# A change to a kernel

A Trainium2 kernel in raw Bass. Each change is traced through the code before it is run; then its result is given, and at the end why.

## The inputs

From the reference program:

~~~python
D_MODEL = 1024
BATCH = 1
SEQ = 256
DEPTH = 1
HEAD_DIM = 64
RWKV_HEADS = 12
RWKV_WIDTH = RWKV_HEADS * HEAD_DIM
DECAY_LORA = 64
ICLR_LORA = 64
GATE_LORA = 128
ATTN_GROUPS = ((128, 1), (512, 4), (2048, 16))
HEADS_PER_GROUP = 4
ATTN_HEADS = HEADS_PER_GROUP * len(ATTN_GROUPS)
ATTN_WIDTH = ATTN_HEADS * HEAD_DIM
ATTN_OUT_WIDTH = HEADS_PER_GROUP * HEAD_DIM
ATTN_BLOCK = 128
ROPE_THETA = 10000.0
D_FF = -(-8 * D_MODEL // (3 * 256)) * 256
SHIFT_WIDTH = 3 * RWKV_WIDTH + DECAY_LORA + ICLR_LORA + GATE_LORA
IN_WIDTH = SHIFT_WIDTH + 3 * ATTN_WIDTH + 2 * D_MODEL
NORM_EPS = 1e-6
GN_EPS = 64e-5
DEPTH_2 = 2
N_META = 16
BLOCK = 128
N_PAD = BLOCK - N_META
FOX_HEADS = 8
FOX_HEAD_DIM = D_MODEL // 16
FOX_WIDTH = FOX_HEADS * FOX_HEAD_DIM
GLA_HEADS = 4
GLA_WIDTH = D_MODEL // 2
GLA_DV = GLA_WIDTH // GLA_HEADS
GLA_DK = GLA_DV // 2
GLA_KWIDTH = GLA_HEADS * GLA_DK
GLA_GATE_RANK = 16
GLA_GATE_TEMP = 16.0
D_FF_2 = ((8 * D_MODEL // 3 + 127) // 128) * 128
def setup_inputs(seed=0):
    out = dict(first_inputs(seed))
    for name, value in second_inputs(seed + 1).items():
        if name != "x":
            out[name + "_2"] = value
    return out
def setup_inputs(seed=0):
    import zlib
    import numpy as np
    out = dict(_drawn_inputs(seed))
    spreads = {}
    factors = {'w2': 8.0,
     'lnx_b': 4.845,
     'g_gla_out_2': 11.777,
     'g_post_ffn1_2': 3.055,
     'g_pre_ffn2_2': 4.045,
     'g_post_ffn2_2': 5.836,
     'b_f_2': 46.968,
     'g_post_mix_2': 3.161}
    for name, (base, spread) in spreads.items():
        noise = np.random.default_rng([zlib.crc32(name.encode()), seed]).standard_normal(out[name].shape)
        drawn = base * np.exp(spread * noise) if base else spread * noise
        out[name] = __import__('jax').numpy.asarray(drawn.astype(out[name].dtype))
    for name, factor in factors.items():
        out[name] = (out[name] * factor).astype(out[name].dtype)
    return out
~~~

## The kernel

This version passes the check below. Parts that the changes do not touch are left out, as marked.

~~~python
from contextlib import ExitStack
import numpy as np
import concourse.bass as bass
from concourse import mybir
F32 = mybir.dt.float32
F32R = mybir.dt.float32r
ALU = mybir.AluOpType
ACT = mybir.ActivationFunctionType
AX = mybir.AxisListType.X
P = 128
D = 1024
KT = D // P
SEQ = 256
META = 16
TOK = META + SEQ
HD = 64
EPS = 1e-6
NEG = -1e30
RW = 768
RT = RW // P
SHIFT_TILES = 20
GN_EPS = 64e-5
DECAY = float(np.exp(-0.5))
CHUNK = 64
NCH = SEQ // CHUNK
FF = 2816
FT = FF // P
GROUPS = ((128, 1), (512, 4), (2048, 16))
LAYERS = 2
FOX_PAIRS = 4
# ... lines 31 to 36 stand in the diff
ADA_LAST = 24 - ADA_PRELOADED
ADA_K = 16
IN1, AB, OUT, GU, DOWN = 27, 8, 4, 22, 8
assert ADA_LAST == IN1 // 2
SINGLES, IN2 = 3, 19
IN2_GATES = 8
M_AB1 = IN1
M_OUT1 = M_AB1 + AB
M_GU1 = M_OUT1 + OUT
M_DOWN1 = M_GU1 + GU
M_LAYER = M_DOWN1 + DOWN
L_GUA, L_DOWNA = 0, GU
L_SINGLE = GU + DOWN
L_IN = L_SINGLE + SINGLES
L_AB = L_IN + IN2
L_OUT = L_AB + AB
L_GUB = L_OUT + OUT
L_DOWNB = L_GUB + GU
L_PANELS = L_DOWNB + DOWN
assert L_PANELS % 2 == 0
T_R, T_K, T_V, T_WA, T_G = 0, 6, 12, 18, 19
T_FQ, T_FK, T_FV, T_GQ, T_GK, T_GV, T_GR, T_GA, T_GB = 0, 4, 8, 12, 14, 16, 20, 24, 32
def vector_table():
    at, cols = {}, 0
    for name, n in (("c", 8), ("b_ada", 48), ("g_pre_mix", 8), ("g_post_mix", 8), ("mu", 20), ("w0", 6), ("a0", 6),
                    ("k_k", 6), ("k_a", 6), ("r_k", 6), ("lnx_w", 6), ("lnx_b", 6), ("g_pre_ffn", 8),
                    ("g_post_ffn", 8)):
        at[name] = (cols, n)
        cols += n
    first = cols
    for name, n in (("pre1", 8), ("post1", 8), ("pre_mix", 8), ("post_mix", 8), ("pre2", 8), ("post2", 8),
                    ("b_alpha", 2), ("b_f", 1), ("g_gla", 4)):
        at[name] = (cols, n)
        cols += n
    per_layer = cols - first
    return at, cols + per_layer * (LAYERS - 1), per_layer
VEC, VEC_COLS, VEC_LAYER = vector_table()
CONST = {}
_at = 0
for _name, _n in (("ident", 128), ("rot", 128), ("mask_att", 768), ("mask_fox", 272), ("up_strict", 64),
                  ("lo_strict", 64), ("up_incl", 64), ("i2", 64), ("pair_ones", 128),
                  ("cos", 256), ("sin", 256), ("gla_mask", 68), ("eye8", 8)):
    CONST[_name] = (_at, _n)
    _at += _n
CONST_COLS = _at
def constants():
    c = np.zeros((P, CONST_COLS), np.float32)
    def put(name, a):
        at, n = CONST[name]
        c[:a.shape[0], at:at + n] = a.reshape(a.shape[0], n)
    i = np.arange(P)
    put("ident", np.eye(P))
    rot = np.zeros((P, P))
    for m in range(P):
        h, o = divmod(m, HD)
        if o < HD // 2:
            rot[h * HD + o + HD // 2, m] = -1.0
        else:
            rot[h * HD + o - HD // 2, m] = 1.0
    put("rot", rot)
    q, k = i[:, None], i[None, :]
    masks = np.zeros((P, 3, 2, P))
    for g, (window, dil) in enumerate(GROUPS):
        before, diag = q + P - k, q - k
        masks[:, g, 0] = np.where((before % dil == 0) & (before <= window), 0.0, NEG)
        masks[:, g, 1] = np.where((diag % dil == 0) & (diag >= 0) & (diag <= window), 0.0, NEG)
    put("mask_att", masks)
    put("mask_fox", np.concatenate([np.zeros((P, 144)), np.where(q >= k, 0.0, NEG)], 1))
    same = (q // CHUNK) == (k // CHUNK)
    s, t = (i % CHUNK)[:, None], np.arange(CHUNK)[None, :]
    put("up_strict", np.where(s < t, 1.0, 0.0))
    put("lo_strict", np.where(s > t, 1.0, 0.0))
    put("up_incl", np.where(s <= t, 1.0, 0.0))
    put("i2", np.where(s == t, 1.0, 0.0))
    put("pair_ones", np.where(same, 1.0, 0.0))
    half = HD // 2
    inv = (10000.0 ** (-np.arange(half, dtype=np.float32) / half)).astype(np.float32)
    ang = np.arange(SEQ, dtype=np.float32)[None, :] * inv[i % half][:, None]
    put("cos", np.cos(ang))
    put("sin", np.sin(ang))
    g = np.arange(GLA_C)
    put("gla_mask", np.where(g[:, None] <= g[None, :], 1.0, 0.0))
    put("eye8", np.eye(8))
# ... lines 120 to 143 left out
def allocate(k, nc, ctx):
# ... lines 145 to 155 left out
    def chain(start, *items):
        out = []
        for name, shape, *dt in items:
            t, start = at(name, shape, dt[0] if dt else F32, offset=start)
            out.append(t)
        return out, start
# ... lines 162 to 165 left out
    k.const = fixed("const", [P, CONST_COLS])
# ... lines 167 to 170 left out
    norm_at = where[0]
    k.sq = fixed("sq", [P, 2, TOK])
    k.sq_post = fixed("sq_post", [P, 4, TOK])
    k.upd = fixed("upd", [P, 2, TOK])
    norm_end = where[0]
    k.mean_ones = fixed("mean_ones", [P, P])
    k.mod = fixed("mod", [P, 48])
    k.fold = fixed("fold", [P, 4, KT])
    k.csil = fixed("csil", [P, KT])
    k.eps = fixed("eps", [P, 2])
    h_at = where[0]
    k.h_hi = fixed("h_hi", [P, KT, TOK], F32R)
    k.h_lo = fixed("h_lo", [P, KT, TOK], F32R)
    k.f = fixed("f", [P, KT, TOK])
    h_end = where[0]
    arena = where[0]
    top = 229344
    (k.a_hi, k.a_lo, k.sig, k.t_ff, k.a_ff), end = chain(
        arena, ("a_hi", [P, FT, TOK], F32R), ("a_lo", [P, FT, TOK], F32R), ("sig", [P, 2, TOK]),
        ("t_ff", [P, 2, TOK]), ("a_ff", [P, 2, TOK]))
    assert end <= top, end
    (k.p_in, k.gates, k.c1), qkv_at = chain(
        arena, ("p_in", [P, SHIFT_TILES, SEQ + 1]), ("gates", [P, 16, SEQ]), ("c1", [P, RT, SEQ]))
    (k.qkv,), late = chain(qkv_at, ("qkv", [P, 18, SEQ]))
    ada_at = top - 4 * ADA_PRELOADED * ADA_K * P
    (k.ada_first,), end = chain(ada_at, ("ada_first", [P, ADA_PRELOADED, ADA_K * P]))
    k.ada_slot = k.ada_first[:, ADA_FIRST, :]
    assert h_end - 4 * KT * TOK <= ada_at and late <= ada_at + 4 * ADA_FIRST * ADA_K * P
    (k.qs, k.kz), end = chain(h_at, ("qs", [P, 3, SEQ]), ("kz", [P, 3, 2, SEQ]),)
    (k.vs, k.vz, k.s_att), end = chain(
        end, ("vs", [P, 3, SEQ]), ("vz", [P, 3, 2, 2, P]), ("s_att", [P, 2, 3, SEQ]))
    (k.rt1, k.rt2), _ = chain(norm_at, ("rt1", [P, 2, SEQ]), ("rt2", [P, 2, SEQ]))
    assert end <= h_end, (end, h_end)
    (k.p_att, k.pt_att, k.st_att), att_end = chain(
        late, ("p_att", [P, 2, 3, SEQ]), ("pt_att", [P, 2, 6, P]), ("st_att", [P, 2, 4]))
    assert att_end <= late + 4 * 2 * RT * SEQ + 96
    (k.bon, k.gate, k.tmp), end = chain(
        qkv_at, ("bon", [P, RT, SEQ]), ("gate", [P, RT, SEQ]), ("tmp", [P, RT, SEQ]))
    assert end <= late
    (k.beta, k.kap), rest = chain(late, ("beta", [P, RT, SEQ]), ("kap", [P, RT, SEQ]))
    (k.sw, k.kk, k.reset, k.w2p, k.a2p), end2 = chain(
        h_at, ("sw", [P, RT, SEQ]), ("kk", [P, RT, SEQ]), ("reset", [P, SEQ]), ("w2p", [P, RW]), ("a2p", [P, RW]))
    (k.g2,), end2 = chain(end2, ("g2", [P, RW]))
    assert end2 <= h_end
    (k.pc, k.yb_keep), rest = chain(rest, ("pc", [P, RT, NCH]), ("yb_keep", [P, 2, SEQ]))
    bd = [P, NCH, P]
    st = [P, NCH, CHUNK]
    names = (("al_bd", bd), ("be_bd", bd), ("ka_bd", bd), ("v_bd", bd), ("xr", bd), ("x_st", st),
             ("x_bd", bd), ("xt_bd", bd), ("rt_bd", bd), ("akt_bd", bd))
    place = h_at
    made = {}
    for name, shape in names:
        (made[name],), place = chain(place, (name, shape))
    assert place <= h_end, (place, h_end)
    h_place = place
    place = rest
    for name, shape in (("qbt", st), ("qkt", st), ("au", bd), ("bet_bd", bd), ("bet_st", st), ("kat_bd", bd),
                        ("vt_bd", bd)):
        (made[name],), place = chain(place, (name, shape))
    assert place <= top, (place, top)
    place = qkv_at + 2 * 4 * RT * SEQ
    for name, shape in (("w_bd", bd), ("u_bd", bd), ("f_st", st), ("n_st", st)):
        (made[name],), place = chain(place, (name, shape))
    assert place <= late, (place, late)
    place = norm_at
    for name, shape in (("vt_st", st), ("u_st", st), ("m_bd", bd), ("s_st", [P, CHUNK]), ("s_bd", [P, 3, P])):
        (made[name],), place = chain(place, (name, shape))
    assert place <= norm_end - 4 * (RT * 32 + SEQ), (place, norm_end)
    place = 16512 + 4 * 2 * FT * P
    second = {}
    for name, t in made.items():
        (second[name],), place = chain(place, (name + "_2nd", list(t.shape)))
    assert place <= 16512 + 4 * 6 * FT * P, place
    k.m = (made, second)
    (k.sel, k.per_head), end = chain(norm_end - 4 * (RT * 32 + SEQ), ("sel", [P, RT * 32]), ("per_head", [32, SEQ]))
    (k.spread,), _ = chain(h_end - 4 * RT * P, ("spread", [32, RT * P]))
    assert end2 <= h_end - 4 * RT * P and h_place <= h_end - 4 * RT * P
    (k.y1_hi, k.y1_lo), end = chain(arena, ("y1_hi", [P, KT, SEQ], F32R), ("y1_lo", [P, KT, SEQ], F32R))
    assert end <= arena + 4 * SHIFT_TILES * (SEQ + 1)
    (k.p2, k.y_hi, k.y_lo), mix_at = chain(
        arena, ("p2", [P, 40, TOK]), ("y_hi", [P, KT, TOK], F32R), ("y_lo", [P, KT, TOK], F32R))
    (k.small, k.wal, k.gcum), end = chain(mix_at, ("small", [P, TOK]), ("wal", [P, 256]), ("gcum", [P, 2, TOK]))
    (k.gst, k.cum, k.lf), end = chain(end, ("gst", [P, 2, 3, GLA_N]), ("cum", [P, TOK]), ("lf", [P, TOK]))
# ... lines 254 to 265 stand in the diff
        k.mix_rest, ("fstat", [P, 2, 4]), ("fy", [P, 2, TOK]))
    assert end <= top
    k.g = ({}, {})
    place, place2, place3 = h_at, norm_at, k.mix_rest
    for s in range(2):
        for name, shape in (("kz", [P, 2, TOK]), ("vt", [GLA_C, GLA_N, 2, P]), ("kt", [GLA_C, GLA_N, P]),
                            ("state", [P, P]), ("scaled", [P, 3, 2, P])):
            (k.g[s][name],), place = chain(place, (f"gla_{name}{s}", shape))
        for name, shape in (("at", [GLA_C, GLA_N, 2, GLA_C]), ("o", [P, 2, TOK])):
            (k.g[s][name],), place2 = chain(place2, (f"gla_{name}{s}", shape))
        (k.g[s]["sq"],), place3 = chain(place3, (f"gla_sq{s}", [P, 2, TOK]))
    assert place <= h_end and place2 <= norm_end and place3 <= gr_at, (place, h_end, place2, norm_end, place3, gr_at)
    k.acc = ctx.enter_context(nc.psum_tensor("acc", [P, 4, 512], F32))
    k.mb = ctx.enter_context(nc.psum_tensor("mb", [P, 4, 512], F32))
    k.stat = k.mb[:, 3, 0:TOK]
def semaphores(k, sem):
    k.landed = (sem("landed0"), sem("landed1"))
    k.ada_first_landed = [sem(f"ada_first_landed{i}") for i in range(ADA_PRELOADED)]
    k.ada_landed = sem("ada_landed")
    k.ada_products = sem("ada_products")
    k.ada_done = sem("ada_done")
    k.hi_ready = sem("hi_ready")
    k.lo_ready = sem("lo_ready")
    k.panel_done = sem("panel_done")
    k.acc_free = sem("acc_free")
    k.x_loaded = sem("x_loaded")
    k.vec_loaded = sem("vec_loaded")
    k.lora_loaded = sem("lora_loaded")
    k.const_loaded = sem("const_loaded")
    k.const_ready = sem("const_ready")
    k.csig = sem("csig")
    k.stored = sem("stored")
    k.sq_ready = sem("sq_ready")
    k.sq_used = sem("sq_used")
    k.sq_post_ready = sem("sq_post_ready")
    k.sums_ready = sem("sums_ready")
    k.stat_done = sem("stat_done")
    k.root_ready = sem("root_ready")
    k.n_ready = sem("n_ready")
    k.hh_ready = sem("hh_ready")
    k.hl_ready = sem("hl_ready")
    k.x_ready = sem("x_ready")
    k.sig_ready = sem("sig_ready")
    k.ah_ready = sem("ah_ready")
    k.al_ready = sem("al_ready")
    k.stage = sem("stage")
    k.pin_ready = sem("pin_ready")
    k.gla_zero = sem("gla_zero")
    k.gates_ready = sem("gates_ready")
    k.merged = sem("merged")
    k.yh_ready = sem("yh_ready")
    k.yl_ready = sem("yl_ready")
    k.t_ready = sem("t_ready")
    k.rot_done = sem("rot_done")
    k.q_copied = sem("q_copied")
    k.att_ready = sem("att_ready")
    k.v_tok = sem("v_tok")
    k.v_evac = sem("v_evac")
    k.scored = sem("scored")
    k.masked = sem("masked")
    k.p_ready = sem("p_ready")
    k.p_norm = sem("p_norm")
    k.p_tr = sem("p_tr")
    k.pt_ready = sem("pt_ready")
    k.pv_done = sem("pv_done")
    k.pv_evac = sem("pv_evac")
    k.wg_ready = sem("wg_ready")
    k.lora_mm = sem("lora_mm")
    k.lora_evac = sem("lora_evac")
    k.kk_sq = sem("kk_sq")
    k.kk_sum = sem("kk_sum")
    k.kk_root = sem("kk_root")
    k.kk_inv = sem("kk_inv")
    k.kk_spread = sem("kk_spread")
    k.gn_inv = sem("gn_inv")
    k.gn_spread = sem("gn_spread")
    k.gn_norm = sem("gn_norm")
    k.gn_affine = sem("gn_affine")
    k.c_ready = sem("c_ready")
    k.exp_ready = sem("exp_ready")
# ... lines 346 to 412 left out
def const(k, name, rows=slice(0, P)):
    at, n = CONST[name]
    return k.const[rows, at:at + n]
def vec(k, name, t=0, layer=None, n=1, rows=slice(0, P)):
# ... lines 417 to 443 left out
def program_sync(k, sp, d):
    W = slice(META, TOK)
# ... lines 446 to 479 left out
def split_lo(k, dve, p, size):
    dve.wait_ge(k.hi_ready, p.count(1))
    k.nc.vector.tensor_tensor(k.w_lo[:, p.par, 0:size * P], k.land[:, p.par, 0:size * P],
                              k.w_hi[:, p.par, 0:size * P].bitcast(F32), ALU.subtract).then_inc(k.lo_ready, 1)
# ... lines 484 to 489 left out
def tile_mm(k, out, par, tile, hi, lo, start, stop):
    c = slice(tile * P, (tile + 1) * P)
    mm = k.nc.tensor.matmul
    mm(out, k.w_hi[:, par, c], hi, start=start, stop=False)
    mm(out, k.w_hi[:, par, c], lo, start=False, stop=False)
    return mm(out, k.w_lo[:, par, c], hi, start=False, stop=stop)
# ... lines 496 to 532 left out
def pe_ada(k, pe, n, slot):
    pe.wait_ge(k.ada_products, n + 1)
    for o in range(2):
        for s in range(2):
            last = k.nc.tensor.matmul(k.mb[:, 2, bass.ds(n * 2 + o, 1)],
                                      k.sq_post[:, 2 * slot + s, o * P:(o + 1) * P],
                                      k.mean_ones[:, 0:1], start=s == 0, stop=s == 1)
    last.then_inc(k.ada_done, 1)
def dve_mod(k, dve, first, n):
    k.nc.vector.scalar_tensor_tensor(k.mod[:, first:first + n], k.mb[:, 2, first:first + n], float(D),
# ... lines 543 to 577 left out
def pe_stat(k, pe, i, W):
    pe.wait_ge(k.sums_ready, i + 1)
    k.nc.tensor.matmul(k.mb[:, 3, 0:W.stop - W.start], k.mean_ones[:, :], k.ssum[:, W],
# ... lines 581 to 613 left out
def dve_pre_apply(k, dve, i, W, gain, shift=None):
# ... lines 615 to 619 left out
    for t in range(KT):
# ... lines 621 to 626 left out
        if shift is None:
            r = v.tensor_tensor(k.h_lo[:, t, W], k.f[:, t, W], hh, ALU.subtract)
        else:
            r = v.scalar_tensor_tensor(k.h_lo[:, t, W], k.f[:, t, W], shift(t), hh, ALU.add, ALU.subtract)
        r.then_inc(k.hl_ready, 1)
def pe_pre(k, pe, i, W):
    for t in range(KT):
        pe.wait_ge(k.sq_ready, i * KT + (t + 1))
        k.nc.tensor.matmul(k.mb[:, 3, 0:W.stop - W.start], k.mean_ones[:, :], k.sq[:, t % 2, W],
# ... lines 636 to 685 left out
def dve_gate_up(k, dve, i, start, W, nxt, loop=0):
    n = W.stop - W.start
    v = k.nc.vector
    def one(t, p, ahead_size):
# ... lines 690 to 698 left out
        v.tensor_tensor(k.a_lo[:, a, W].rearrange("p a n -> p (a n)"), k.a_ff[:, p.par, W],
                        k.a_hi[:, a, W].rearrange("p a n -> p (a n)").bitcast(F32),
                        ALU.subtract).then_inc(k.al_ready, 1)
# ... lines 702 to 734 left out
def dve_merge(k, dve, i, start, n, ga, gb, W, nxt, loop=0):
    v = k.nc.vector
    def one(t, p, ahead_size):
# ... lines 738 to 747 left out
        v.tensor_tensor(k.h_lo[:, a, W].rearrange("p a n -> p (a n)"), k.sq_post[:, p.par, 0:n],
                        k.h_hi[:, a, W].rearrange("p a n -> p (a n)").bitcast(F32),
                        ALU.subtract).then_inc(k.yl_ready, 1)
# ... lines 751 to 758 left out
def tile(a, i, cols=slice(None), rows=slice(0, P)):
    return a[rows, bass.ds(i, 1), cols].rearrange("p a n -> p (a n)")
def over(a, n, axis=1):
    return a.unsqueeze(axis).broadcast_to([a.shape[0], n, a.shape[1]])
HALVES = (slice(0, HD), slice(HD, P))
# ... lines 764 to 773 left out
def pe_att(k, pe):
    nc = k.nc
    ident = const(k, "ident")
    with pe.Fori(0, 2) as hp:
        pe.wait_ge(k.pv_evac, hp + 1)
        for g in range(3):
            for b in range(2):
                last = nc.tensor.matmul(k.mb[:, g, b * SEQ:(b + 1) * SEQ], const(k, "rot"),
# ... lines 782 to 859 left out
def dve_att(k, dve):
    v = k.nc.vector
    mask = const(k, "mask_att").rearrange("p (g n) -> p g n", g=3)
    dve.wait_ge(k.gates_ready, 1)
    with dve.Fori(0, 2) as hp:
        dve.drain()
        dve.wait_ge(k.rot_done, hp + 1)
        for g in range(3):
            for b in range(2):
                rt1, rt2 = k.rt1[:, b, :], k.rt2[:, b, :]
                v.tensor_tensor(rt1, tile(k.qkv, hp + (b * 6 + 2 * g)), const(k, "cos"), ALU.mult)
                v.tensor_tensor(rt2, k.mb[:, g, b * SEQ:(b + 1) * SEQ], const(k, "sin"), ALU.mult)
# ... lines 872 to 878 left out
        for qb in range(2):
            n = (qb + 1) * P
            cols = slice((1 - qb) * P, 2 * P)
            for h in range(2):
                bank = (k.mb, k.acc)[h]
                dve.wait_ge(k.scored, hp * 4 + (2 * qb + h + 1))
                v.scalar_tensor_tensor(k.s_att[:, h, 0:2, 0:n],
                                       bank[:, 1, :].rearrange("p (g n) -> p g n", g=2)[:, :, 0:n], HD ** -0.5,
                                       mask[:, 0:2, cols], ALU.mult, ALU.add)
                v.scalar_tensor_tensor(k.s_att[:, h, 2, 0:n], bank[:, 2, 0:n], HD ** -0.5, mask[:, 2, cols],
# ... lines 889 to 900 left out
def pool_shift(k, pool):
    g = k.nc.gpsimd
    with pool.Fori(0, SHIFT_TILES // 2) as i:
        pool.wait_ge(k.pin_ready, i + 1)
        two = bass.ds(i * 2, 2)
        g.tensor_tensor(k.c1[:, 0:2, :], k.p_in[:, two, 0:SEQ], k.p_in[:, two, 1:SEQ + 1], ALU.subtract)
        pool.drain()
        mu = k.vec[:, bass.ds(i * 2 + VEC["mu"][0], 2)].unsqueeze(2).broadcast_to([P, 2, SEQ])
# ... lines 909 to 923 left out
def pe_pair_sums(k, pe, ready, src, done):
    pe.wait_ge(ready, 1)
    s = src[:, :, :].rearrange("p t n -> p (t n)")
    for b in range(3):
        last = k.nc.tensor.matmul(k.mb[:, b, :], const(k, "pair_ones"), s[:, b * 512:(b + 1) * 512],
# ... lines 929 to 944 left out
def pe_rwkv_prep(k, pe):
    mm = k.nc.tensor.matmul
    x = slice(1, SEQ + 1)
# ... lines 948 to 950 left out
    for c in range(RT):
        b, cols = 2 * (c % 2), slice(c * P, (c + 1) * P)
# ... lines 953 to 960 left out
def act_rwkv_prep(k, act):
    a = k.nc.scalar.activation
    x = slice(1, SEQ + 1)
# ... lines 964 to 966 left out
    a(k.p_in[0:HD, T_WA, x], k.p_in[0:HD, T_WA, x], ACT.Tanh)
# ... lines 968 to 982 left out
def dve_rwkv_prep(k, dve):
    v = k.nc.vector
    x = slice(1, SEQ + 1)
# ... lines 986 to 999 left out
    tt(sw, c1, sw, ALU.subtract).then_inc(k.c_ready, 1)
# ... lines 1001 to 1039 left out
def pool_rwkv_pairs(k, pool):
    with pool.Fori(0, RT // 2) as j:
        for s in STREAMS:
            pair = j * 2 + s
            pool.wait_ge(k.tok_mm, nth(j, 4, 3, s))
            x = slice(1, SEQ + 1)
# ... lines 1046 to 1050 left out
ROUNDS = 6
def pe_rwkv_pairs(k, pe):
    nc = k.nc
    mm = nc.tensor.matmul
    ident = const(k, "ident")
    half = CHUNK
    banks = (k.mb, k.acc)
    def c_(c, n=P):
        return slice(c * n, (c + 1) * n)
    with pe.Fori(0, RT // 2) as j:
# ... lines 1061 to 1086 left out
        for r in range(ROUNDS):
            for s in STREAMS:
# ... lines 1089 to 1094 left out
                for c in range(NCH):
                    if r < ROUNDS - 1:
                        mm(bank[:, 0, c_(c, half)], m["xt_bd"][:, c, :], m["x_st"][:, c, :], start=True, stop=True)
                    lo = half if r == ROUNDS - 1 else 0
                    hi = half if r == 0 else P
                    last = mm(bank[:, 1, c * P + lo:c * P + hi], m["x_bd"][:, c, :], m["xr"][:, c, lo:hi],
# ... lines 1101 to 1139 left out
def act_rwkv_pairs(k, act):
# ... lines 1141 to 1154 left out
    with act.Fori(0, RT // 2) as j:
        for s in STREAMS:
            m, pair = k.m[s], j * 2 + s
            act.wait_ge(k.tok_mm, nth(j, 4, 3, s))
            for h, rows in enumerate(HALVES):
                a(m["ka_bd"][rows, :, HALVES[h]], chunks(tile(k.kap, pair, rows=rows)), ACT.Copy)
                last = a(m["v_bd"][rows, :, HALVES[h]], chunks(tile(k.p_in, pair + T_V, slice(1, SEQ + 1), rows)),
# ... lines 1162 to 1191 left out
def dve_rwkv_pairs(k, dve):
# ... lines 1193 to 1195 left out
    ui, us, ls, i2 = (const(k, n) for n in ("up_incl", "up_strict", "lo_strict", "i2"))
# ... lines 1197 to 1206 left out
    with dve.Fori(0, RT // 2) as j:
        for s in STREAMS:
            m = k.m[s]
            dve.wait_ge(k.gram, nth(j, 1, 0, s))
            stt(m["xr"][:, :, 0:half], blocks(s, 0, P)[:, :, half:P], -1.0, over(us, NCH), ALU.mult, ALU.mult)
            stt(m["x_st"][:, :, :], blocks(s, 2, half), -1.0, over(ls, NCH), ALU.mult, ALU.mult)
            tt(m["qbt"][:, :, :], blocks(s, 0, P)[:, :, 0:half], over(ui, NCH), ALU.mult)
            tt(m["qkt"][:, :, :], blocks(s, 1, P)[:, :, 0:half], over(ui, NCH), ALU.mult)
            for h, rows in enumerate(HALVES):
                last = tt(m["akt_bd"][rows, :, HALVES[h]], blocks(s, 1, P)[rows, :, half:P], over(us[rows], NCH),
# ... lines 1217 to 1219 left out
        for s in STREAMS:
            m = k.m[s]
            tt(m["xr"][:, :, half:P], m["xr"][:, :, 0:half], over(i2, NCH), ALU.add)
# ... lines 1223 to 1257 left out
        for s in STREAMS:
            m, pair = k.m[s], j * 2 + s
            dve.wait_ge(k.mfn_mm, nth(j, 1, 0, s))
            for h, rows in enumerate(HALVES):
                tt(m["m_bd"][rows, 0:NCH - 1, HALVES[h]], blocks(s, 0, half)[rows, 0:NCH - 1],
                   over(i2[rows], NCH - 1), ALU.add)
            tt(m["f_st"][:, :, :], blocks(s, 1, half), chunks(tile(k.p_in, pair + T_R, slice(1, SEQ + 1))),
# ... lines 1265 to 1289 left out
def act_rwkv_out(k, act):
# ... lines 1291 to 1294 left out
    a(k.per_head[:, :], k.acc[0:32, 3, 0:SEQ], ACT.Sqrt, bias=k.eps[0:32, 1:2],
      scale=1.0 / HD).then_inc(k.gn_root, 1)
# ... lines 1297 to 1303 left out
def dve_rwkv_out(k, dve):
# ... lines 1305 to 1311 left out
    v.scalar_tensor_tensor(flat3, k.mb[:, 0:3, :], -1.0 / HD, flat3, ALU.mult, ALU.add)
    dve.drain()
    tt(k.tmp[:, :, :], c1, c1, ALU.mult).then_inc(k.gn_sq, 1)
    dve.wait_ge(k.gn_root, 1)
    v.reciprocal(k.per_head[:, :], k.per_head[:, :]).then_inc(k.gn_inv, 1)
    dve.wait_ge(k.gn_spread, 1)
    c4 = c1.rearrange("p (b t) n -> p b t n", b=3)
    tt(c4, c4, three_banks(k.acc), ALU.mult).then_inc(k.gn_norm, 1)
    dve.wait_ge(k.gn_affine, 1)
    tt(c1, c1, k.bon[:, :, :], ALU.add)
    dve.drain()
    tt(c1, c1, k.gate[:, :, :], ALU.mult)
    dve.drain().then_inc(k.gn_root, 1)
    dve.wait_ge(k.gn_root, 3)
    tt(k.y1_lo[:, 0:RT, :], c1, k.y1_hi[:, 0:RT, :].bitcast(F32), ALU.subtract)
    tt(k.y1_lo[:, RT:KT, :], k.yb_keep[:, :, :], k.y1_hi[:, RT:KT, :].bitcast(F32), ALU.subtract)
    dve.drain()
FF_ROWS = slice(32, 40)
def pe_gates2(k, pe, l):
    pe.wait_ge(k.dec_in, l * 16 + 16)
    for t in range(2):
        last = k.nc.tensor.matmul(k.mb[:, t, 0:TOK], k.wal[:, t * P:(t + 1) * P], k.small[:, :], start=True, stop=True)
    last.then_inc(k.dec_mm, 1)
def act_gates2_step(k, act, l, step):
    a = k.nc.scalar.activation
    s = 1.0 / 16.0
    if step == 0:
        a(k.lf[0:8, :], k.small[FF_ROWS, :], ACT.Abs, bias=vec(k, "b_f", layer=l, rows=FF_ROWS))
        act.wait_ge(k.dec_mm, l + 1)
        for t in range(2):
            a(k.e1[:, t, :], k.mb[:, t, 0:TOK], ACT.Abs, bias=vec(k, "b_alpha", t, l))
        act.drain().then_inc(k.dec_abs, 1)
    elif step == 1:
        a(k.lf[0:8, :], k.lf[0:8, :], ACT.Exp, scale=-1.0)
        a(k.e1[:, :, :], k.e1[:, :, :], ACT.Exp, scale=-1.0)
        act.drain()
    elif step == 2:
        a(k.lf[0:8, :], k.lf[0:8, :], ACT.Ln, bias=1.0)
        a(k.e1[:, :, :], k.e1[:, :, :], ACT.Ln, bias=1.0).then_inc(k.dec_exp, 1)
    elif step == 3:
        a(k.gr_[:, :, :], k.p2[:, T_GR:T_GR + 4, :], ACT.Sigmoid)
    elif step == 6:
        act.wait_ge(k.gz_ready, l + 1)
        a(k.e1[:, :, :], k.e2[:, :, :], ACT.Exp, scale=s)
        a(k.gst[:, :, :, :], k.gst[:, :, :, :], ACT.Exp, scale=s)
        act.drain()
        a(k.e2[:, :, :], k.e2[:, :, :], ACT.Exp, scale=-s).then_inc(k.gexp_ready, 1)
def dve_gates2_step(k, dve, l, step):
    v = k.nc.vector
    if step == 1:
        v.tensor_scalar(k.cum[0:8, :], k.small[FF_ROWS, :], vec(k, "b_f", layer=l, rows=FF_ROWS), 0.0, ALU.add,
                        ALU.min)
        dve.wait_ge(k.dec_abs, l + 1)
        for t in range(2):
            v.tensor_scalar(k.gcum[:, t, :], k.mb[:, t, 0:TOK], vec(k, "b_alpha", t, l), 0.0, ALU.add, ALU.min)
        v.memset(k.e2[:, :, :], 1.0)
        dve.drain()
    elif step == 3:
        dve.wait_ge(k.dec_exp, l + 1)
        v.tensor_tensor(k.lf[0:8, :], k.cum[0:8, :], k.lf[0:8, :], ALU.subtract)
        v.tensor_tensor(k.e1[:, :, :], k.gcum[:, :, :], k.e1[:, :, :], ALU.subtract)
        dve.drain()
        v.tensor_tensor_scan(k.cum[0:8, :], k.e2[0:8, 0, :], k.lf[0:8, :], 0.0, ALU.mult, ALU.add)
        dve.drain()
        v.memset(k.e2[:, :, 0:TOK:GLA_C], 0.0)
        dve.drain()
    elif step == 4:
        for t in range(2):
            v.tensor_tensor_scan(k.gcum[:, t, :], k.e2[:, t, :], k.e1[:, t, :], 0.0, ALU.mult, ALU.add)
        dve.drain()
    elif step == 5:
        for t in range(2):
            g = k.gcum[:, t, :].rearrange("p (n c) -> p n c", n=GLA_N)
            mid = g[:, :, GLA_C // 2:GLA_C // 2 + 1]
            v.tensor_tensor(k.e2[:, t, :].rearrange("p (n c) -> p n c", n=GLA_N), g,
                            mid.broadcast_to([P, GLA_N, GLA_C]), ALU.subtract)
            v.tensor_copy(k.gst[:, t, 0, :], mid.rearrange("p n c -> p (n c)"))
            v.tensor_copy(k.gst[:, t, 1, :], g[:, :, GLA_C - 1:GLA_C].rearrange("p n c -> p (n c)"))
            v.tensor_tensor(k.gst[:, t, 2, :], g[:, :, GLA_C - 1:GLA_C].rearrange("p n c -> p (n c)"),
                            mid.rearrange("p n c -> p (n c)"), ALU.subtract)
# ... lines 1392 to 1401 stand in the diff
        v.scalar_tensor_tensor(q, q, HD ** -0.5, k.e1[:, :, :], ALU.mult, ALU.mult)
        v.tensor_tensor(kk, kk, k.e2[:, :, :], ALU.mult)
def act_branch_gates(k, act, l, start, loop):
    def one(i, p, ahead_size):
        ahead(split_hi, k, act, p, ahead_size, IN_K)
        if i == 0:
            act.wait_ge(k.acc_free, p.count(2))
        act.wait_ge(k.panel_done, p.count(3))
        at = T_GA + 2 * i
        k.nc.scalar.activation(k.p2[:, at:at + 2, :], k.acc[:, 2 * p.par:2 * p.par + 2, 0:TOK],
                               ACT.Sigmoid).then_inc(k.acc_free, 1)
        act_gates2_step(k, act, l, i)
    section(act, start, IN2_GATES, one, loop, (AB_K, AB_K), unrolled=True)
def dve_branch_gates(k, dve, l, start, loop):
    def one(i, p, ahead_size):
        ahead(split_lo, k, dve, p, ahead_size, IN_K)
        dve_gates2_step(k, dve, l, i)
    section(dve, start, IN2_GATES, one, loop, (AB_K, AB_K), unrolled=True)
FOX_STEPS = [(i, b) for i in range(FOX_PAIRS) for b in range(3)]
def fox_nth(l, q, h):
    return l * (2 * len(FOX_STEPS)) + (2 * q + h + 1)
def pool_fox(k, pool):
    k.nc.gpsimd.memset(k.fkz[:, :, :, :], 0.0)
    k.nc.gpsimd.memset(k.fvz[:, :, :, :, :], 0.0)
    pool.drain()
def pe_fox(k, pe, l):
    nc = k.nc
    ident = const(k, "ident")
    def token_major(i):
        for b, (lo, hi) in enumerate(BLOCKS):
            last = nc.tensor.transpose(k.mb[0:hi - lo, 3, b * P:(b + 1) * P], k.p2[:, T_FV + i, lo:hi], ident)
        last.then_inc(k.fox_tok, 1)
    def scores(q):
        i, b = FOX_STEPS[q]
        lo, hi = BLOCKS[b]
        for h in range(2):
            if b == 0:
                pe.wait_ge(k.fox_copy, l * FOX_PAIRS + (i + 1))
            if q > 0:
                pe.wait_ge(k.fox_masked, fox_nth(l, q - 1, h))
            out = k.mb[:, h, 0:hi]
            nc.tensor.matmul(out, k.p2[:, T_FQ + i, lo:lo + P], k.fkz[:, i % 2, h, 0:hi], start=True, stop=False)
            nc.tensor.matmul(out, k.minus8[:, :], k.cumz[:, i * 2 + h, 0:hi],
                             start=False, stop=True).then_inc(k.fox_sc, 1)
    token_major(0)
    scores(0)
    for q, (i, b) in enumerate(FOX_STEPS):
        lo, hi = BLOCKS[b]
        n = hi - lo
        for h in range(2):
            pe.wait_ge(k.fox_norm, fox_nth(l, q, h))
            settle(k, pe)
            tr = (k.mb[:, 2, :], k.acc[:, 2, :])[h]
            for c in range(b + 1):
                clo, chi = BLOCKS[c]
                last = nc.tensor.transpose(tr[0:chi - clo, c * P:c * P + n], k.fp[0:n, h, clo:chi],
                                           ident[0:n, 0:n])
            last.then_inc(k.fox_tr, 1)
        if q + 1 < len(FOX_STEPS):
            scores(q + 1)
        if b == 1 and i + 1 < FOX_PAIRS:
            token_major(i + 1)
        pe.wait_ge(k.fox_tok_evac, l * FOX_PAIRS + (i + 1))
        if b == 0 and i > 1:
            pe.wait_ge(k.t_ready, l * FOX_PAIRS + i)
        for h in range(2):
            pe.wait_ge(k.fox_pt, fox_nth(l, q, h))
            settle(k, pe)
            for c in range(b + 1):
                clo, chi = BLOCKS[c]
                last = nc.tensor.matmul(k.acc[:, i % 2, lo:hi], k.fvz[0:chi - clo, i % 2, c, h, :],
                                        k.fpt[0:chi - clo, h, c, 0:n],
                                        start=(h == 0 and c == 0), stop=(h == 1 and c == b))
            last.then_inc(k.fox_pv, 1)
def act_fox(k, act, l):
    a = k.nc.scalar.activation
    def keys(i):
        for h, rows in enumerate(HALVES):
            last = a(k.fkz[rows, i % 2, h, :], k.p2[rows, T_FK + i, :], ACT.Copy)
        last.then_inc(k.fox_copy, 1)
# ... lines 1482 to 1493 left out
    for q, (i, b) in enumerate(FOX_STEPS):
        lo, hi = BLOCKS[b]
        n = hi - lo
        for h in range(2):
# ... lines 1498 to 1500 left out
            a(k.fp[0:n, h, 0:hi], k.fs[0:n, h, 0:hi], ACT.Exp, bias=k.fstat[0:n, h, 0:1],
# ... lines 1502 to 1518 left out
def dve_fox(k, dve, l):
    v = k.nc.vector
    mask = const(k, "mask_fox")
# ... lines 1522 to 1524 left out
    def output_lo(i):
        dve.wait_ge(k.y_ready, l * FOX_PAIRS + (i + 1))
        v.tensor_tensor(k.y_lo[:, i, :], k.fy[:, i % 2, :], k.y_hi[:, i, :].bitcast(F32), ALU.subtract)
    for q, (i, b) in enumerate(FOX_STEPS):
        lo, hi = BLOCKS[b]
        n = hi - lo
        at = (TOK - P) - lo
        for h in range(2):
            dve.wait_ge(k.fox_sc, fox_nth(l, q, h))
            v.scalar_tensor_tensor(k.fs[0:n, h, 0:hi], k.mb[0:n, h, 0:hi], HD ** -0.5, mask[0:n, at:at + hi],
                                   ALU.mult, ALU.add).then_inc(k.fox_masked, 1)
            dve.drain()
            v.tensor_reduce(k.fstat[0:n, h, 0:1], k.fs[0:n, h, 0:hi], AX, ALU.max, negate=True).then_inc(k.max_ready, 1)
        if b == 0 and i > 0:
            output(i - 1)
        for h in range(2):
# ... lines 1541 to 1543 left out
            v.tensor_scalar(k.fp[0:n, h, 0:hi], k.fp[0:n, h, 0:hi], k.fstat[0:n, h, 2:3], None,
# ... lines 1545 to 1554 left out
def gla_chunk(n):
    return slice(n * GLA_C, (n + 1) * GLA_C)
def pe_gla(k, pe, l):
    nc = k.nc
    mm = nc.tensor.matmul
    ident = const(k, "ident")
    banks = (k.mb, k.acc)
    for s in STREAMS:
        for n in range(GLA_N):
            nc.tensor.transpose(banks[s][0:GLA_C, 2, n * P:(n + 1) * P], k.p2[:, T_GK + s, gla_chunk(n)], ident)
            for h in range(2):
                last = nc.tensor.transpose(banks[s][0:GLA_C, h, n * P:(n + 1) * P],
                                           k.p2[:, T_GV + 2 * s + h, gla_chunk(n)], ident)
        last.then_inc(k.gla_tok, 1)
    for s in STREAMS:
        pe.wait_ge(k.gla_copy, nth(l, 1, 0, s))
        for h in range(2):
            if h == 1:
                pe.wait_ge(k.gla_tok_evac, nth(l, 1, 0, s))
            for n in range(GLA_N):
                c = gla_chunk(n)
                last = mm(banks[s][0:GLA_C, 3 - h, c], k.g[s]["kz"][:, h, c], k.p2[:, T_GQ + s, c],
# ... lines 1577 to 1584 left out
    for s in STREAMS:
        pe.wait_ge(k.gla_att_evac, nth(l, 1, 0, s))
        pe.wait_ge(k.gla_state_evac, l + 1)
        for h in range(2):
            for n in range(GLA_N):
# ... lines 1590 to 1592 left out
                if n > 0:
                    last = mm(out, k.g[s]["scaled"][:, n - 1, h, :], k.p2[:, T_GQ + s, c], start=False, stop=True)
        last.then_inc(k.gla_o, 1)
    for s in STREAMS:
        pe.wait_ge(k.gla_sq, nth(l, 1, 0, s))
        for h in range(2):
            last = mm(banks[s][:, h, 0:TOK], k.mean_ones[:, :], k.g[s]["sq"][:, h, :], start=True, stop=True)
        last.then_inc(k.gla_mean, 1)
def act_gla(k, act, l):
# ... lines 1602 to 1605 left out
    for s in STREAMS:
        for h, rows in enumerate(HALVES):
            last = a(k.g[s]["kz"][rows, h, :], k.p2[rows, T_GK + s, :], ACT.Copy)
# ... lines 1609 to 1624 left out
    for s in STREAMS:
        act.wait_ge(k.gla_mean, nth(l, 1, 0, s))
        last = a(k.g[s]["sq"][:, :, :], banks[s][:, 0:2, 0:TOK], ACT.Sqrt, bias=k.eps[:, 0:1], scale=float(D) / P)
# ... lines 1628 to 1632 left out
def dve_gla(k, dve, l):
    v = k.nc.vector
    gm = const(k, "gla_mask", slice(0, GLA_C))
# ... lines 1636 to 1638 left out
    for s in STREAMS:
        dve.wait_ge(k.gla_att, nth(l, 1, 0, s))
        for h in range(2):
            last = v.tensor_tensor(k.g[s]["at"][:, :, h, :],
                                   banks[s][0:GLA_C, 3 - h, 0:TOK].rearrange("p (n c) -> p n c", n=GLA_N),
                                   over(gm, GLA_N), ALU.mult)
# ... lines 1645 to 1666 left out
    v.tensor_tensor(k.gr_[:, :, :], k.gr_[:, :, :], k.p2[:, T_GR:T_GR + 4, :], ALU.mult)
    for s in STREAMS:
# ... lines 1669 to 1676 left out
        v.tensor_tensor(o[:, :, :], o[:, :, :], k.gr_[:, 2 * s:2 * s + 2, :], ALU.mult).then_inc(k.wh_y, 1)
    dve.drain()
    for s in STREAMS:
        at = 4 + 2 * s
        dve.wait_ge(k.gyh_ready, nth(l, 1, 0, s))
        v.tensor_tensor(k.y_lo[:, at:at + 2, :], k.g[s]["o"][:, :, :], k.y_hi[:, at:at + 2, :].bitcast(F32),
                        ALU.subtract)
W1 = slice(META, TOK)
W2 = slice(0, TOK)
# ... lines 1686 to 1734 left out
def program_scalar(k, act, d):
# ... lines 1736 to 1738 left out
    act.dma_start(k.const[:, :], d["const"]).then_inc(k.const_loaded, 16)
# ... lines 1740 to 1786 left out
def program_vector(k, dve):
# ... lines 1788 to 1836 left out
    with dve.Fori(0, LAYERS) as l:
# ... lines 1838 to 1845 left out
        def single(i):
            return k.small[:, :].unsqueeze(1) if i == 0 else k.p2[:, i - 1:i, :]
        dve_copy_out(k, dve, M_LAYER + L_SINGLE, SINGLES, 1, single, TOK, AB_K, (IN_K, IN_K), loop)
        dve_copy_out(k, dve, M_LAYER + L_IN, IN2 - IN2_GATES, 2, lambda i: k.p2[:, bass.ds(i * 2 + 2, 2), :], TOK,
# ... lines 1850 to 1858 left out
        dve_merge(k, dve, l + 1, M_LAYER + L_AB, TOK, lambda t: tile(k.p2, t + T_GA), lambda t: tile(k.p2, t + T_GB),
# ... lines 1860 to 1865 left out
def program_gpsimd(k, pool, d):
    g = k.nc.gpsimd
    g.memset(k.mean_ones[:, :], 1.0 / D)
# ... lines 1869 to 1919 left out
def lay_out(x):
# ... lines 1921 to 1940 left out
    d["const"] = constants()
# ... lines 1942 to 1949 left out
    low[0, 0:HD] = f["w2"][0]
    low[1, HD:P] = f["a2"][0]
    d["w2"], d["a2"], d["g2"] = low[0], low[1], f["g2"][0]
    c = np.arange(RW)
    heads = (c[:, None] // HD == np.arange(32)[None, :]).astype(np.float32)
# ... lines 1955 to 1963 left out
    def split_in(l):
        w = f["w_in_2"][l]
        fq, fk, fv, ff, gq, gk, gv, ga, gr, ma, mb = (w[:, e - s:e] for s, e in zip(sizes, ends))
        small = np.zeros((D, P), np.float32)
# ... lines 1968 to 1978 left out
def kernel(**inputs):
# ... lines 1980 to 1987 left out
    return np.ascontiguousarray(got.transpose(2, 1, 0).reshape(1, SEQ, D))
~~~

## The check

Each version is built for the chip and then run in the instruction-level simulator with its race detector on. The run must end, and the outputs must be finite and agree with the reference within bounds. A version can fail by a data race, a semaphore race, a deadlock, NaN or inf, wrong values, a read of memory that it has not written, or a refusal by the build. The simulator fills memory that was never written with NaN and refuses most reads of bytes that still belong to an earlier tile.

## Change 1, to the kernel above

~~~diff
--- before.py
+++ after.py
@@ -31,6 +31,7 @@
 GLA_C = 68
 GLA_N = TOK // GLA_C
 BLOCKS = ((0, 16), (16, 144), (144, 272))
+CUM_HI, CUM_LO, CUM_ROWS = slice(0, 8), slice(32, 40), 40
 GU_K, DOWN_K, IN_K, AB_K, OUT_K = 16, FT, 16, 8, 16
 ADA_FIRST, ADA_MORE = 8, 3
 ADA_PRELOADED = ADA_FIRST + ADA_MORE
@@ -254,12 +255,12 @@
     k.mix_rest = end
     (k.e1, k.e2), end = chain(end, ("e1", [P, 2, TOK]), ("e2", [P, 2, TOK]))
     gr_at = end
-    (k.minus8, k.gr_), end = chain(end, ("minus8", [8, P]), ("gr_", [P, 4, TOK]))
+    (k.minus8, k.gr_), end = chain(end, ("minus8", [CUM_ROWS, P], F32R), ("gr_", [P, 4, TOK]))
     assert end <= top, (end, top)
     (k.fkz, k.fvz, k.fs, k.fp, k.fpt), end = chain(
         h_at, ("fkz", [P, 2, 2, TOK]), ("fvz", [P, 2, 3, 2, P]),
         ("fs", [P, 2, TOK]), ("fp", [P, 2, TOK]), ("fpt", [P, 2, 3, P]))
-    (k.cumz,), end2 = chain(norm_at, ("cumz", [8, 8, TOK]))
+    (k.cumz,), end2 = chain(norm_at, ("cumz", [CUM_ROWS, 8, TOK], F32R))
     assert end2 <= norm_end
     assert end <= h_end, (end, h_end)
     (k.fstat, k.fy), end = chain(
@@ -1392,10 +1393,18 @@
         dve.drain()
         v.tensor_scalar(k.e2[:, :, :], k.e2[:, :, :], 80.0 * 16, -80.0 * 16, ALU.min, ALU.max).then_inc(k.gz_ready, 1)
     elif step == 6:
-        eye = const(k, "eye8", slice(0, 8))
-        v.memset(k.minus8[:, :], -float(HD) ** 0.5)
-        v.tensor_tensor(k.cumz[:, :, :], over(k.cum[0:8, :], 8), eye.unsqueeze(2).broadcast_to([8, 8, TOK]),
-                        ALU.mult)
+        eye = const(k, "eye8", slice(0, 8)).unsqueeze(2).broadcast_to([8, 8, TOK])
+        v.tensor_scalar(k.minus8[:, :], k.mean_ones[0:CUM_ROWS, :], -float(HD) ** 0.5 * D, None, ALU.mult)
+        v.tensor_scalar(k.cumz[:, :, :], k.p2[0:CUM_ROWS, 0:8, :], 0.0, None, ALU.mult)
+        dve.drain()
+        v.tensor_copy(k.cumz[CUM_HI, 0, :], k.cum[0:8, :])
+        dve.drain()
+        v.tensor_tensor(k.lf[0:8, :], k.cum[0:8, :], k.cumz[CUM_HI, 0, :].bitcast(F32), ALU.subtract)
+        dve.drain()
+        v.tensor_tensor(k.cumz[CUM_LO], over(k.lf[0:8, :], 8), eye, ALU.mult)
+        v.tensor_copy(k.lf[0:8, :], k.cumz[CUM_HI, 0, :].bitcast(F32))
+        dve.drain()
+        v.tensor_tensor(k.cumz[CUM_HI], over(k.lf[0:8, :], 8), eye, ALU.mult)
     elif step == 7:
         dve.wait_ge(k.gexp_ready, l + 1)
         q, kk = k.p2[:, T_GQ:T_GQ + 2, :], k.p2[:, T_GK:T_GK + 2, :]
~~~

### Trace

1. The hunks, in order.
   - Constants: `CUM_HI` is rows 0:8, `CUM_LO` is rows 32:40, and `CUM_ROWS` is 40.
   - `allocate`: `minus8` goes from [8, 128] F32 to [40, 128] F32R. `cumz` goes from [8, 8, 272] F32 to [40, 8, 272] F32R. Offsets stay as they were.
   - Step 6 of `dve_gates2_step`: the memset of `minus8` becomes a scaled copy of `mean_ones`. `cumz` is zero-filled from `p2`, and `cum` is then split into a high and a low part through `lf`, spread along a diagonal with `eye8`. Four drains are added. No semaphore or PSUM bank is added, but the second matmul of `scores` in `pe_fox` now contracts 40 rows of F32R.

2. Space. Bytes per partition follow the free dimensions only. `minus8` stays at 128*4 = 512, so `gr_` does not move. `cumz` is 8*272*4 = 8704. The region from `norm_at` holds `sq` 2176, `sq_post` 4352 and `upd` 2176, which is 8704, so `assert end2 <= norm_end` holds with equality, as before. The larger `cumz` only covers more partitions of the same bytes.

3. Does using partitions 8 to 39 of those bytes meet a neighbour that the old rows 0 to 7 did not? The second-layer tenants of the norm bytes are the norm buffers `sq`, `sq_post` and `upd` and, in GLA, `at` [68 partitions] and `o` [128]. All of these include partitions 0 to 7 of the same bytes, so an order that separates whole tenants already had to separate these. For `minus8`, `fstat` and `fy` start at `mix_rest` and take 32 + 2176 bytes, short of `gr_at`, which is 4352 bytes further on. `gla_sq` is held below `gr_at` by an assert. No new neighbour appears.

4. `v.tensor_scalar(k.minus8[:, :], k.mean_ones[0:CUM_ROWS, :], -float(HD) ** 0.5 * D, None, ALU.mult)`. The shapes are [40, 128] on both sides. Python gives -(64**0.5)*1024 = -8192, and `g.memset(k.mean_ones[:, :], 1.0 / D)` stores 1/1024, so each entry is exactly -8, which a reduced mantissa also holds.

5. The read of `mean_ones` by the vector engine is new in this function. Is the gpsimd memset ordered before it? The direct wait lies in lines left out. However, `pe_stat` and `pe_pre` use `mean_ones` as an operand, and this DVE has long consumed the statistics and `ada_done` products that PE made from it before any second-layer gate step. The order therefore arrives through PE, and no printed line writes the buffer again.

6. `v.tensor_scalar(k.cumz[:, :, :], k.p2[0:CUM_ROWS, 0:8, :], 0.0, None, ALU.mult)`. Could 0.0 times something produce NaN? Panels 0 to 7 of `p2` are the FOX queries and keys. `single(1)` and `single(2)` write `p2` tiles 0 and 1, and `k.p2[:, bass.ds(i * 2 + 2, 2), :]` for i = 0 to 10 writes tiles 2 to 23. The same engine wrote all of them before the gate panels, and drains in steps 1, 3 and 4 come between. They are finite projections over all 128 partitions and all 272 columns, so the result is zero (of either sign). Other engines only read these tiles at this point in the printed code.

7. The high part. After a drain, `tensor_copy(k.cumz[CUM_HI, 0, :], k.cum[0:8, :])` rounds `cum` to F32R. The zero fill of those bytes is behind the drain. `cum` came from the scan in step 3, which a drain follows. Another drain precedes the subtract `lf = cum - hi`, whose inputs both start at partition 0. The write to `lf` follows its last reader, the step 3 scan, by several drains; ScalarE's last printed use is step 2, ordered by `dec_exp`.

8. The low part. `v.tensor_tensor(k.cumz[CUM_LO], over(k.lf[0:8, :], 8), eye, ALU.mult)` has three [8, 8, 272] patterns. Both SBUF inputs start in quadrant 0, so the hang the Trainium skill describes in "VectorE: DVE Perf Modes", for two inputs in different quadrants, needs something absent here. The output starts at partition 32, a quadrant boundary; the passing `cum` line moves rows from 32 to 0 in the same manner.

9. The next line, `v.tensor_copy(k.lf[0:8, :], k.cumz[CUM_HI, 0, :].bitcast(F32))`, overwrites `lf` with no drain after the multiply that reads it. Is that a race? It is write-after-read on one engine. The Trainium skill's VectorE page says the next op starts only when the pipe empties, except an op that is not held may start earlier; its warning concerns read-after-write, a later reader seeing stale data. For a write to overtake here, the copy would have to pass the multiply's reads in a strict FIFO. The multiply streams 2176 elements with `lf` repeating, so its last reads come late, but its input is consumed before the following instruction's first result leaves the pipe. This is the one unfenced pair. Read-after-write does not occur: the copy reads rows 0:8 and the multiply wrote rows 32:40.

10. A drain follows, then `cumz[CUM_HI]` = `lf` * eye. It rewrites row block 0:8, all eight heads, after the copy's read of `cumz[CUM_HI, 0]`. `lf` then holds an already rounded value, and multiplication by 1 or 0 keeps it. Row p, head j therefore holds hi[p] when p = j and zero otherwise; rows 32 + p hold lo likewise; rows 8 to 31 hold zero in every head. Head 0's temporary full column in rows 1 to 7 is wiped by this write.

11. The consumer: `nc.tensor.matmul(out, k.minus8[:, :], k.cumz[:, i * 2 + h, 0:hi], start=False, stop=True)`. It contracts 40 rows and gives -8*(hi + lo) of head i*2+h, the same quantity as before: i = 0, h = 0 picks head 0, and i = 3, h = 1 picks head 7. Widths are 16, 144 and 272, each inside one 2 KiB bank. Both operands are F32R and every element came from an instruction writing that dtype. The preceding matmul in the group is F32, but PSUM accumulates in fp32 and `start=True` on it sets the bits of the columns `0:hi`. Two rounded pieces keep far more of `cum` than one.

12. Does PE still wait for the final write? The printed order has the `cumz` write at the end of step 6 without a drain, exactly where the old one ended, and step 7 follows in the same section. The handover to PE lies in lines left out; its position relative to the final write is not moved. The next layer's overwrite of `cumz` and `minus8` sits at the same step too.

13. Weighing. Values agree, bytes are all written before the first read, space closes at 8704 against 8704, and no wait changed. The riskiest access is the undrained overwrite of `lf` in step 9, a write-after-read closed by in-order execution on the vector engine, with the `dve.drain()` after it closing the read that follows. The forecast is that the version should pass, with a data race on `lf` the main residual risk.

Verdict before the run: it passes the check (chance of passing: 82 in 100).

### Result

The version failed with a data race.

~~~text
RaceCondition: Single-core race (core 0)
WRITE(lf_167) without proper synchronization with prior op READ(lf_167) which is DVE instruction #1126, but this WRITE is only synchronized with DVE instructions through #1125.
Prior Instruction I-10733 : DVE TensorTensor out=[dt.float32r@cumz_177_set+69632:[[2176, 8], [1, 2176]]] in=[dt.float32@lf_167_set:[[272, 8], [0, 8], [1, 272]], dt.float32@const_53_set+2260:[[2268, 8], [1, 8], [0, 272]]] op=AluOpType.mult 
Current Instruction I-10734 : DVE TensorCopy out=[dt.float32@lf_167_set:[[272, 8], [1, 272]]] in=[dt.float32@cumz_177_set:[[2176, 8], [1, 272]]] 
~~~

## Why change 1 failed

Another version passed the same check. Against the failing version:

~~~diff
--- before.py
+++ after.py
@@ -1395,16 +1395,17 @@
     elif step == 6:
         eye = const(k, "eye8", slice(0, 8)).unsqueeze(2).broadcast_to([8, 8, TOK])
         v.tensor_scalar(k.minus8[:, :], k.mean_ones[0:CUM_ROWS, :], -float(HD) ** 0.5 * D, None, ALU.mult)
-        v.tensor_scalar(k.cumz[:, :, :], k.p2[0:CUM_ROWS, 0:8, :], 0.0, None, ALU.mult)
+        v.memset(k.cumz[:, :, :].bitcast(F32), 0.0)
         dve.drain()
         v.tensor_copy(k.cumz[CUM_HI, 0, :], k.cum[0:8, :])
         dve.drain()
-        v.tensor_tensor(k.lf[0:8, :], k.cum[0:8, :], k.cumz[CUM_HI, 0, :].bitcast(F32), ALU.subtract)
-        dve.drain()
-        v.tensor_tensor(k.cumz[CUM_LO], over(k.lf[0:8, :], 8), eye, ALU.mult)
-        v.tensor_copy(k.lf[0:8, :], k.cumz[CUM_HI, 0, :].bitcast(F32))
-        dve.drain()
-        v.tensor_tensor(k.cumz[CUM_HI], over(k.lf[0:8, :], 8), eye, ALU.mult)
+        hi, lo = (k.gcum[0:8, i, :] for i in range(2))
+        v.tensor_copy(hi, k.cumz[CUM_HI, 0, :].bitcast(F32))
+        dve.drain()
+        v.tensor_tensor(lo, k.cum[0:8, :], hi, ALU.subtract)
+        v.tensor_tensor(k.cumz[CUM_HI], over(hi, 8), eye, ALU.mult)
+        dve.drain()
+        v.tensor_tensor(k.cumz[CUM_LO], over(lo, 8), eye, ALU.mult)
     elif step == 7:
         dve.wait_ge(k.gexp_ready, l + 1)
         q, kk = k.p2[:, T_GQ:T_GQ + 2, :], k.p2[:, T_GK:T_GK + 2, :]
~~~

The rule comes from the message: a write on the DVE queue counts as ordered only behind instructions that a synchronization covers, and queue order supplies none.

The high/low split reused one buffer for two values. `v.tensor_tensor(k.cumz[CUM_LO], over(k.lf[0:8, :], 8), eye, ALU.mult)` reads `lf` as DVE instruction #1126 (I-10733). The next instruction, `v.tensor_copy(k.lf[0:8, :], k.cumz[CUM_HI, 0, :].bitcast(F32))` (I-10734), overwrites the same bytes. The drain above the multiply covers instructions through #1125, and the drain below the copy comes too late.

The passing version holds the parts apart, in `hi, lo = (k.gcum[0:8, i, :] for i in range(2))`. Each part is written once in this step, and a `dve.drain()` lies between that write and the multiply that reads it. No pending read is overwritten, so the hazard is cured. The new memset of `cumz` has no part in this.

Only the checker objects. On the chip, by a model on the Trainium skill's VectorE page that no vendor document describes, an instruction whose output starts in another quadrant than the last SBUF output is held until every earlier Vector instruction has finished. The multiply writes from partition 69632/2176 = 32 and the copy from partition 0, so the copy is held. Not run.

The trace in hindsight. Step 9 reached the exact pair, quoted it, called it "the one unfenced pair", and step 13 then closed it on "in-order execution on the vector engine". The trace assumed that FIFO issue orders a later write behind an earlier read for the checker.

Step 9's argument for the chip also lacked its support. It said the multiply's input "is consumed before the following instruction's first result leaves the pipe". Only the held rule, which the step never applied with the output quadrants 1 and 0, supports that order on the chip.

The printed kernel showed the convention. In step 3 the scan reads `k.e2[0:8, 0, :]`, a drain follows, and only then comes `v.memset(k.e2[:, :, 0:TOK:GLA_C], 0.0)`. In step 6 of the scalar engine, `act.drain()` lies between reading `k.e2` and overwriting it.

The other steps' counts, 8704 bytes, 4352 bytes and -8, hold on a recount. Step 13 named the right residual risk but gave it too little weight.

To carry over. When a change reuses a scratch buffer within one engine's instruction run, look for a drain or wait between the last read of the old value and the write of the new one. This race detector does not accept DVE queue order for that pair, even where the chip would hold the second instruction.
